# A change to a kernel

A Trainium2 kernel in raw Bass. Each change is traced through the code before it is run; then its result is given, and at the end why.

## The inputs

From the reference program:

~~~python
D_MODEL = 1024
BATCH = 1
SEQ = 512
DEPTH = 2
N_A_LAYERS = DEPTH // 2
N_B_LAYERS = DEPTH - N_A_LAYERS
CONV_WIDTH = 2 * D_MODEL
CONV_KERNEL = 31
N_HEADS = 16
QK_NOPE_DIM = 128
QK_ROPE_DIM = 64
V_HEAD_DIM = 128
KV_LORA_RANK = D_MODEL // 4
Q_LORA_RANK = D_MODEL // 2
ROPE_THETA = 10000.0
Q_BLOCK = 128
LN_EPS = 1e-5
RMS_EPS = 1e-6
MASK_VALUE = -1e30
kernel_name = "yoco_conformer_conv_mla_deepnorm"
_drawn_inputs = setup_inputs
def setup_inputs(seed: int = 0) -> dict:
    key = jax.random.key(seed)
    ks = jax.random.split(key, 20)
    f32 = jnp.float32
    beta = (8.0 * DEPTH) ** -0.25
    E = CONV_WIDTH
    HV = N_HEADS * V_HEAD_DIM
    def dense(k, shape, fan_in, scale=1.0):
        return jax.random.normal(k, shape, f32) * (scale * fan_in ** -0.5)
    def gain(k, shape):
        return 1.0 + 0.02 * jax.random.normal(k, shape, f32)
    def small(k, shape):
        return 0.02 * jax.random.normal(k, shape, f32)
    return {
        "x": jax.random.normal(ks[0], (BATCH, SEQ, D_MODEL), f32),
        "positions": jnp.broadcast_to(jnp.arange(SEQ, dtype=jnp.int32), (BATCH, SEQ)),
        "ln_g": gain(ks[1], (DEPTH, D_MODEL)),
        "ln_b": small(ks[2], (DEPTH, D_MODEL)),
        "a_w_in": dense(ks[3], (N_A_LAYERS, D_MODEL, 3 * E), D_MODEL),
        "a_b_in": small(ks[4], (N_A_LAYERS, 3 * E)),
        "a_conv_w": dense(ks[5], (N_A_LAYERS, CONV_KERNEL, E), CONV_KERNEL),
        "a_conv_b": small(ks[6], (N_A_LAYERS, E)),
        "a_norm_g": gain(ks[7], (N_A_LAYERS, E)),
        "a_norm_b": small(ks[8], (N_A_LAYERS, E)),
        "a_w_out": dense(ks[9], (N_A_LAYERS, E, D_MODEL), E, beta),
        "a_b_out": small(ks[10], (N_A_LAYERS, D_MODEL)),
        "kv_w_down": dense(ks[11], (D_MODEL, KV_LORA_RANK + QK_ROPE_DIM), D_MODEL),
        "kv_norm_g": gain(ks[12], (KV_LORA_RANK,)),
        "kv_w_uk": dense(ks[13], (KV_LORA_RANK, N_HEADS, QK_NOPE_DIM), KV_LORA_RANK),
        "kv_w_uv": dense(ks[14], (KV_LORA_RANK, N_HEADS, V_HEAD_DIM), KV_LORA_RANK),
        "b_w_in": dense(ks[15], (N_B_LAYERS, D_MODEL, Q_LORA_RANK + HV), D_MODEL),
        "b_q_norm_g": gain(ks[16], (N_B_LAYERS, Q_LORA_RANK)),
        "b_w_uq": dense(ks[17], (N_B_LAYERS, Q_LORA_RANK, N_HEADS, QK_NOPE_DIM + QK_ROPE_DIM), Q_LORA_RANK),
        "b_w_out": dense(ks[18], (N_B_LAYERS, HV, D_MODEL), HV, beta),
    }
def setup_inputs(seed=0):
    import zlib
    import numpy as np
    out = dict(_drawn_inputs(seed))
    spreads = {}
    factors = {'a_b_in': 8.0,
     'a_conv_b': 8.0,
     'a_norm_g': 8.0,
     'a_norm_b': 8.0,
     'a_b_out': 4.085,
     'kv_norm_g': 8.0,
     'b_q_norm_g': 8.0}
    for name, (base, spread) in spreads.items():
        noise = np.random.default_rng([zlib.crc32(name.encode()), seed]).standard_normal(out[name].shape)
        drawn = base * np.exp(spread * noise) if base else spread * noise
        out[name] = __import__('jax').numpy.asarray(drawn.astype(out[name].dtype))
    for name, factor in factors.items():
        out[name] = (out[name] * factor).astype(out[name].dtype)
    return out
~~~

## The kernel

This version passes the check below. Parts that the changes do not touch are left out, as marked.

~~~python
from contextlib import ExitStack
import numpy as np
import concourse.bass as bass
from concourse import mybir
F32 = mybir.dt.float32
F32R = mybir.dt.float32r
I32 = mybir.dt.int32
ALU = mybir.AluOpType
ACT = mybir.ActivationFunctionType
P = 128
BANK = 512
DEPTH = 2
D_MODEL = 1024
SEQ = 512
CONV_WIDTH = 2 * D_MODEL
TAPS = 31
PAD = TAPS - 1
N_HEADS = 16
NOPE = 128
ROPE = 64
V_DIM = 128
KV_RANK = D_MODEL // 4
Q_RANK = D_MODEL // 2
ALPHA = (2.0 * DEPTH) ** 0.25
LN_EPS = 1e-5
RMS_EPS = 1e-6
MASK_VALUE = -1e30
MAX_START = -3e38
SM_SCALE = float((NOPE + ROPE) ** -0.5)
ROPE_THETA = 10000.0
KD = D_MODEL // P
CT = CONV_WIDTH // P
RT = SEQ // P
KQ = Q_RANK // P
KV = KV_RANK // P
PAIRS = N_HEADS // 2
HALVES = D_MODEL // BANK
ROUND = 4
ROUNDS = CT // ROUND
CHUNK = KD * P
Z0 = 2 * CT
OUT0 = Z0 + CT
LAT0 = OUT0 + CT
LATENTS = KV + 1 + KQ
ROPE_CHUNK = LAT0 + KV
BZ0 = LAT0 + LATENTS
FIN0 = BZ0 + N_HEADS
RAW_SLOTS = 2
SLOTS = 4
RESIDENT = SLOTS
UK, UV, QN, QR = 0, KV * 2 * NOPE, 2 * KV * 2 * NOPE, 2 * KV * 2 * NOPE + KQ * 2 * NOPE
BUNDLE = QR + KQ * 2 * ROPE
V_BIN = 0
V_CONVB = V_BIN + 3 * CT
V_NG = V_CONVB + CT
V_NB = V_NG + CT
V_KVG = V_NB + CT
V_QG = V_KVG + KV
V_ALL = V_QG + KQ
TWO_PI = 2.0 * np.pi
PI_A = 6.28125
PI_B = float(np.float32(np.floor((TWO_PI - PI_A) * 2.0 ** 20) / 2.0 ** 20))
PI_C = float(np.float32(TWO_PI - PI_A - PI_B))
ROUNDER = 1.5 * 2.0 ** 23
PI_SAFE = 3.1415925
def wait(eng, semaphore, value):
    if not isinstance(value, int) or value > 0:
        eng.wait_ge(semaphore, value)
def trunk_kernel(nc, x, positions, ln_g, ln_b, a_w_in, a_b_in, a_conv_w, a_conv_b, a_norm_g,
# ... lines 70 to 74 left out
    w_out_a = a_w_out.rearrange("a (k p) n -> (a k) p n", p=P)
# ... lines 76 to 81 left out
    with ExitStack() as ctx:
        def sem(name):
            return ctx.enter_context(nc.semaphore(name))
        place = [-(-nc.sbuf_base // 32) * 32]
        def region(words):
            at = place[0]
            place[0] = at + -(-words * 4 // 32) * 32
            assert place[0] <= nc.sbuf_usable_end
            return at
        def at(name, base, offset_words, shape, dtype=F32):
            return nc.alloc_sbuf_tensor_at(name, shape, dtype, offset=base + 4 * offset_words)
        def own(name, shape, dtype=F32):
            words = 1
            for n in shape[1:]:
                words *= n
            return at(name, region(words), 0, shape, dtype)
        TILE = SEQ
# ... lines 99 to 106 left out
        ones = own("ones", [P, P])
# ... lines 108 to 124 left out
        w_raw = [at(f"w_raw{i}", reg_w, i * CHUNK, [P, CHUNK]) for i in range(RAW_SLOTS)]
# ... lines 126 to 134 left out
        var_a = at("var_a", reg_x, 2 * TILE, [P, SEQ])
        std_a = at("std_a", reg_x, 3 * TILE, [P, SEQ])
# ... lines 137 to 148 left out
        acc = at("acc", reg_acc, 0, [P, CT, SEQ])
# ... lines 150 to 152 left out
        g_hi = at("g_hi", reg_u, 0, [P, CT, SEQ], F32R)
        g_lo = at("g_lo", reg_z, 0, [P, CT, SEQ], F32R)
        csum = at("csum", reg_e, 0, [P, SEQ])
        vsum = at("vsum", reg_e, TILE, [P, SEQ])
# ... lines 157 to 193 left out
        fg_hi = [at(f"fg_hi{i}", reg_u, i * TILE, [P, SEQ], F32R) for i in range(4)]
        fg_lo = [at(f"fg_lo{i}", reg_u, (4 + i) * TILE, [P, SEQ], F32R) for i in range(4)]
        bank = [ctx.enter_context(nc.psum_tensor(f"bank{i}", [P, BANK], F32)) for i in range(8)]
        x_landed = [sem(f"x_landed{r}") for r in range(RT)]
        small_landed = sem("small_landed")
        w_landed = [sem(f"w_landed{i}") for i in range(RAW_SLOTS)]
# ... lines 200 to 205 left out
        evacuated = sem("evacuated")
# ... lines 207 to 211 left out
        mean_done, centered, squared, vsum_done, var_done = (
            sem("mean_done"), sem("centered"), sem("squared"), sem("vsum_done"), sem("var_done"))
        var_ready, std_ready, stat_step, rstd_ready = (
            sem("var_ready"), sem("std_ready"), sem("stat_step"), sem("rstd_ready"))
        scaled, silu_done, gated, g_hi_ready, g_lo_ready = (
            sem("scaled"), sem("silu_done"), sem("gated"), sem("g_hi_ready"), sem("g_lo_ready"))
# ... lines 218 to 228 left out
            sem("bundle_landed"), sem("bundle_hi_ready"), sem("bundle_lo_ready"))
        proj_done, proj_hi_ready, proj_lo_ready = sem("proj_done"), sem("proj_hi_ready"), sem("proj_lo_ready")
        q_swapped, rope_step, qr_rotated, qr_hi_ready, qr_lo_ready = (
            sem("q_swapped"), sem("rope_step"), sem("qr_rotated"), sem("qr_hi_ready"), sem("qr_lo_ready"))
        scores_done, masked, neg_top_ready, exp_done, inv_ready, prob_ready = (
            sem("scores_done"), sem("masked"), sem("neg_top_ready"), sem("exp_done"),
            sem("inv_ready"), sem("prob_ready"))
        prob_turned, pt_hi_ready, pt_lo_ready, pv_done, gate_ready = (
            sem("prob_turned"), sem("pt_hi_ready"), sem("pt_lo_ready"), sem("pv_done"), sem("gate_ready"))
        ln_rows_landed = sem("ln_rows_landed")
        stored = sem("stored")
        SMALL_DMAS = 9
        MEAN_AT = 10
        PROJ_BANK = (5, 6, 7, 5, 6, 7, 5)
        SQUARE_STEPS = (2 * KV - 1, 2 * KV - 1 + 2 * KQ - 1)
        def landed_value(c):
            extra = 16 if isinstance(c, int) and c >= ROPE_CHUNK and (c - ROPE_CHUNK) % RAW_SLOTS == 0 else 0
            return 16 * (c // RAW_SLOTS + 1) + extra
        def heads_loop(eng, step):
            with eng.Fori(0, ROUNDS - 1) as g:
                for s in range(1, ROUND + 1):
                    step(g, s)
            for s in range(1, ROUND):
                step(ROUNDS - 1, s)
        block = ctx.enter_context(nc.Block())
        @block.sync
        def _(sp):
            for r in range(RT):
                sp.dma_start(x_in[:, r, :], x_rows[:, r, :]).then_inc(x_landed[r], 16)
                if r == 0:
# ... lines 259 to 267 left out
                    sp.dma_start(pos_int[:], positions.broadcast_to([P, SEQ])).then_inc(small_landed, 16)
            def raw_free(c):
                wait(sp, w_hi_ready, c - RAW_SLOTS + 1)
                wait(sp, w_lo_ready, c - RAW_SLOTS + 1)
            def load_columns(c, slot, source, column, n=P):
                sp.dma_start(w_raw[slot][:].rearrange("p (k m) -> p k m", m=P),
                             source[:, :, bass.ds(column, P)]).then_inc(w_landed[slot], 16)
            def load_value_gate(j):
                for s in range(ROUND):
                    for w in range(2):
                        raw_free(2 * ROUND * j + 2 * s + w)
                        load_columns(None, w, w_in_a, w * CONV_WIDTH + (ROUND * j + s) * P)
            load_value_gate(0)
            with sp.Fori(1, ROUNDS) as j:
                load_value_gate(j)
            with sp.Fori(0, ROUNDS) as j:
                for s in range(ROUND):
                    raw_free(Z0 + ROUND * j + s)
                    load_columns(None, s % 2, w_in_a, 2 * CONV_WIDTH + (ROUND * j + s) * P)
            sp.wait_ge(w_used, OUT0)
            sp.dma_start(res[:], x_rows).then_inc(res_landed, 16)
            sp.dma_start(ln_rows[:, 0, :], ln_g[0:1, :].broadcast_to([P, D_MODEL])).then_inc(res_landed, 16)
            sp.dma_start(ln_rows[:, 1, :], ln_b[0:1, :].broadcast_to([P, D_MODEL])).then_inc(res_landed, 16)
            sp.dma_start(ln_rows[:, 2, :], a_b_out.broadcast_to([P, D_MODEL])).then_inc(res_landed, 16)
            for k in range(CT):
                raw_free(OUT0 + k)
                sp.dma_start(w_raw[k % 2][:], w_out_a[k]).then_inc(w_landed[k % 2], 16)
            if only_a:
                for r in range(RT):
                    sp.wait_ge(row_ready, r + 1)
                    sp.dma_start(out_rows[:, r, :], res[:, r, :]).then_inc(stored, 16)
                sp.wait_ge(stored, 16 * RT)
                return
            for n in range(LATENTS):
                c = LAT0 + n
                raw_free(c)
                if n < KV:
                    load_columns(c, c % 2, w_down, n * P)
                elif n == KV:
                    halves = w_raw[c % 2][:].rearrange("p (k b m) -> p b k m", b=2, m=ROPE)
                    for b in range(2):
                        sp.dma_start(halves[:, b], w_down[:, :, KV_RANK:KV_RANK + ROPE]
                                     ).then_inc(w_landed[c % 2], 16)
                else:
                    load_columns(c, c % 2, w_in_b, (n - KV - 1) * P)
            for i in range(ROUND):
                raw_free(BZ0 + i)
                load_columns(None, (BZ0 + i) % 2, w_in_b, Q_RANK + i * P)
            sp.wait_ge(evacuated, OUT0 + KV + 1)
            for b in range(4):
                sp.dma_start(k_swap[32 * b:32 * b + 32, :], lat[32 * (b ^ 1):32 * (b ^ 1) + 32, KV, :]
# ... lines 319 to 336 left out
            def swap_rotary(p):
                sp.wait_ge(proj_hi_ready, 7 * p + 3)
                for b in range(4):
                    sp.dma_start(qr_swap[32 * b:32 * b + 32, :], qr_raw[32 * (b ^ 1):32 * (b ^ 1) + 32, :]
                                 ).then_inc(q_swapped, 16)
# ... lines 342 to 350 left out
            for k in range(CT):
                c = FIN0 + k
                raw_free(c)
                sp.dma_start(w_raw[c % 2][:], w_out_b[k]).then_inc(w_landed[c % 2], 16)
                if k == 1:
                    sp.wait_ge(pv_done, N_HEADS)
                    sp.dma_start(ln_rows_b[:, 0, :], ln_g[1:2, :].broadcast_to([P, D_MODEL])
                                 ).then_inc(ln_rows_landed, 16)
# ... lines 359 to 377 left out
            def split_lo(c, raw, slot):
                pool.wait_ge(w_hi_ready, c + 1)
                wait(pool, w_used, c - SLOTS + 1)
                nc.gpsimd.tensor_tensor(w_lo[slot][:], w_raw[raw][:], w_hi[slot][:].bitcast(F32),
                                        ALU.subtract).then_inc(w_lo_ready, 1)
            def glu(t, slot):
                pool.wait_ge(evacuated, 2 * t + 2)
                nc.gpsimd.tensor_tensor(u[:, bass.ds(t, 1), PAD:].rearrange("p o n -> p (o n)"), val[slot][:], sig[slot][:],
                                        ALU.mult).then_inc(u_ready, 1)
            def value_gate(j):
                for s in range(ROUND):
                    t = ROUND * j + s
                    for w in range(2):
                        split_lo(2 * t + w, w, (2 * s + w) % SLOTS)
                    if not isinstance(t, int) or t > 0:
                        glu(t - 1, (s - 1) % 2)
                    if not isinstance(j, int) or j > 0:
                        if s < 2:
                            conv_matrices(j, s)
                        if s == 2:
                            conv_input_lo(j)
            def conv_matrices(j, part):
                pool.wait_ge(w_used, 2 * ROUND * j - 1)
                lo, hi = (0, TAPS // 2) if part == 0 else (TAPS // 2, TAPS)
                n = hi - lo
                taps = conv_w_hi[:, bass.ds(j * (ROUND * TAPS) - TAPS + lo, n)].bitcast(F32)
                nc.gpsimd.tensor_tensor(diag_hi[:, lo:hi, :],
                                        ident[:].unsqueeze(1).broadcast_to([P, n, P]),
                                        taps.unsqueeze(2).broadcast_to([P, n, P]),
                                        ALU.mult).then_inc(diag_hi_ready, 1)
            def conv_input_lo(j):
                pool.wait_ge(cu_hi_ready, j)
                nc.gpsimd.tensor_tensor(cu_lo[:], u[:, bass.ds(ROUND * j - 1, 1), :].rearrange("p o n -> p (o n)"),
                                        cu_hi[:].bitcast(F32), ALU.subtract).then_inc(cu_lo_ready, 1)
# ... lines 412 to 424 left out
            def rstd_of_row(n):
                pool.wait_ge(var_row_ready, n + 1)
                nc.gpsimd.tensor_scalar(rstd_row[:, 0:1], mean_var[:, 1:2], LN_EPS, None, ALU.add
                                        ).then_inc(rstd_step, 1)
                pool.wait_ge(rstd_step, n + 1)
                nc.gpsimd.tensor_tensor(rstd_row[:, 1:2], rstd_row[:, 0:1], minus_half[:], ALU.pow
                                        ).then_inc(rstd_row_ready, 1)
            def add_ln_bias(n, r, rows):
                pool.wait_ge(row_scaled, n + 1)
                nc.gpsimd.tensor_tensor(res[:, r, :], res[:, r, :], rows[:, 1, :], ALU.add
                                        ).then_inc(row_ready, 1)
# ... lines 436 to 455 left out
            def split_bundle_lo(p, slot):
                for part, (lo, hi) in enumerate(((0, QN), (QN, BUNDLE))):
                    pool.wait_ge(bundle_hi_ready, 2 * p + part + 1)
                    nc.gpsimd.tensor_tensor(bundle_lo[slot][:, lo:hi], bundle_raw[:, lo:hi],
                                            bundle_hi[slot][:, lo:hi].bitcast(F32), ALU.subtract
                                            ).then_inc(bundle_lo_ready, 1)
            def rotate(p, slot):
                pool.wait_ge(q_swapped, 64 * (p + 1))
                nc.gpsimd.tensor_tensor(qr_raw[:], qr_raw[:], cos[:], ALU.mult).then_inc(rope_step, 1)
                nc.gpsimd.tensor_tensor(qr_swap[:], qr_swap[:], sin[:], ALU.mult).then_inc(rope_step, 1)
                pool.wait_ge(rope_step, 2 * p + 2)
                nc.gpsimd.tensor_tensor(qr_raw[:], qr_raw[:], qr_swap[:], ALU.add).then_inc(qr_rotated, 1)
                pool.wait_ge(qr_hi_ready, p + 1)
                nc.gpsimd.tensor_tensor(qr_lo[slot][:], qr_raw[:], qr_hi[slot][:].bitcast(F32), ALU.subtract
                                        ).then_inc(qr_lo_ready, 1)
# ... lines 471 to 488 left out
        def _(act):
            for q in range(2 * RT):
# ... lines 491 to 495 left out
                if q == 1:
# ... lines 497 to 500 left out
                    nc.scalar.activation(vec[:], bank[5][:, 0:V_ALL], ACT.Copy).then_inc(vec_ready, 1)
            def split_hi(c, raw, slot, landed):
                act.wait_ge(w_landed[raw], landed)
                wait(act, w_used, c - SLOTS + 1)
                nc.scalar.activation(w_hi[slot][:], w_raw[raw][:], ACT.Copy).then_inc(w_hi_ready, 1)
            def keep_value_gate(t, s):
                wait(act, u_ready, t - 1)
                act.wait_ge(w_used, 2 * t + 1)
                nc.scalar.activation(val[s % 2][:], bank[2 * s % 4][:], ACT.Identity,
                                     bias=vec[:, bass.ds(V_BIN + t, 1)]).then_inc(evacuated, 1)
                act.wait_ge(w_used, 2 * t + 2)
                nc.scalar.activation(sig[s % 2][:], bank[(2 * s + 1) % 4][:], ACT.Sigmoid,
                                     bias=vec[:, bass.ds(V_BIN + CT + t, 1)]).then_inc(evacuated, 1)
            def value_gate(j):
                for s in range(ROUND):
# ... lines 516 to 527 left out
            def conv_matrices(j, part):
                if part == 0:
                    act.wait_ge(w_used, 2 * ROUND * j - 1)
                for k in range(*((0, TAPS // 2) if part == 0 else (TAPS // 2, TAPS))):
                    nc.scalar.activation(
                        diag_lo[:, k, :], ident[:], ACT.Copy,
                        scale=conv_w_lo[:, bass.ds(j * (ROUND * TAPS) - TAPS + k, 1)].bitcast(F32)
                    ).then_inc(diag_lo_ready, 1)
            def conv_input_hi(j):
                act.wait_ge(u_ready, ROUND * j)
                nc.scalar.activation(cu_hi[:], u[:, bass.ds(ROUND * j - 1, 1), :].rearrange("p o n -> p (o n)"),
                                     ACT.Copy).then_inc(cu_hi_ready, 1)
            def keep_conv(j):
                act.wait_ge(pe_conv_done, j)
                nc.scalar.activation(acc[:, bass.ds(ROUND * j - 1, 1), :].rearrange("p o n -> p (o n)"), bank[6][:],
                                     ACT.Identity, bias=vec[:, bass.ds(V_CONVB + ROUND * j - 1, 1)]
                                     ).then_inc(pe_conv_kept, 1)
# ... lines 545 to 554 left out
            def keep_z(i):
                act.wait_ge(w_used, Z0 + i + 1)
                nc.scalar.activation(z_a[:, i, :], bank[i % 4][:], ACT.Silu,
                                     bias=vec[:, V_BIN + 2 * CT + i:V_BIN + 2 * CT + i + 1]
                                     ).then_inc(evacuated, 1)
            def z_split(i):
                c = Z0 + i
                split_hi(c, c % 2, c % SLOTS, landed_value(c))
            def square(t):
                act.wait_ge(centered, t + 1)
                wait(act, vsum_done, t - 1)
                nc.scalar.activation(sq[t % 2][:], acc[:, t, :], ACT.Square).then_inc(squared, 1)
            def branch_silu(t):
                act.wait_ge(scaled, t + 1)
                nc.scalar.activation(acc[:, t, :], acc[:, t, :], ACT.Silu,
                                     bias=vec[:, V_NB + t:V_NB + t + 1], scale=vec[:, V_NG + t:V_NG + t + 1]
                                     ).then_inc(silu_done, 1)
            for i in range(CT):
                z_split(i)
                if i == 0:
                    keep_value_gate(CT - 1, CT - 1)
                if i < 2:
                    conv_matrices(ROUNDS, i)
                if i == 2:
                    conv_input_hi(ROUNDS)
                if i == 3:
                    keep_conv(ROUNDS)
                if i >= 3:
                    keep_z(i - 3)
                if MEAN_AT + 2 <= i < MEAN_AT + 6:
                    for t in range(4 * (i - MEAN_AT - 2), 4 * (i - MEAN_AT - 2) + 4):
                        square(t)
            def branch_hi(k):
                act.wait_ge(gated, k + 1)
                nc.scalar.activation(g_hi[:, k, :], acc[:, k, :], ACT.Copy).then_inc(g_hi_ready, 1)
            for i in range(CT - 3, CT):
                keep_z(i)
            for i in range(2):
                split_hi(OUT0 + i, i % 2, i % SLOTS, landed_value(OUT0 + i))
            act.wait_ge(var_ready, 1)
            nc.scalar.activation(std_a[:], var_a[:], ACT.Sqrt).then_inc(std_ready, 1)
            for t in range(CT):
                branch_silu(t)
                if t >= 4 and t < 12:
                    branch_hi(t - 4)
                if t in (6, 9):
                    c = OUT0 + t // 3
                    split_hi(c, c % 2, c % SLOTS, landed_value(c))
            for k in range(CT):
                c = OUT0 + k
                if k >= SLOTS:
                    split_hi(c, c % 2, c % SLOTS, landed_value(c))
                if k < CT - 8:
                    branch_hi(8 + k)
                if 3 <= k < 3 + RT:
                    r = k - 3
                    act.wait_ge(res_landed, 64)
                    nc.scalar.activation(res[:, r, :], res[:, r, :], ACT.Copy, scale=ALPHA
                                         ).then_inc(res_scaled, 1)
            if only_a:
                return
            act.wait_ge(g_lo_ready, CT)
            for q in range(2 * RT):
                r, half = q // 2, q % 2
# ... lines 619 to 625 left out
            def keep_latent(n):
                act.wait_ge(w_used, LAT0 + n + 1)
                nc.scalar.activation(lat[:, n, :], bank[n % 4][:], ACT.Copy).then_inc(evacuated, 1)
            def keep_gate(i):
                act.wait_ge(w_used, BZ0 + i + 1)
                nc.scalar.activation(gate[:, i, :], bank[(LATENTS + i) % 4][:], ACT.Silu).then_inc(evacuated, 1)
            def latent_hi(m, out_ap, in_ap):
                act.wait_ge(lat_scaled, m + 1)
                nc.scalar.activation(out_ap, in_ap, ACT.Copy).then_inc(lat_hi_ready, 1)
            for n in range(2, LATENTS + N_HEADS):
                c = LAT0 + n
# ... lines 637 to 643 left out
                if n == LATENTS + 7:
                    act.wait_ge(b_var_ready, 2)
                    nc.scalar.activation(b_std[:], b_var[:], ACT.Sqrt).then_inc(b_std_ready, 1)
                if n == LATENTS + 10:
                    for k in range(KV):
# ... lines 649 to 655 left out
            def split_bundle_hi(p, slot):
                act.wait_ge(bundle_landed, 96 * (p + 1))
                wait(act, proj_done, 7 * (p - 1))
                for lo, hi in ((0, QN), (QN, BUNDLE)):
                    nc.scalar.activation(bundle_hi[slot][:, lo:hi], bundle_raw[:, lo:hi], ACT.Copy
                                         ).then_inc(bundle_hi_ready, 1)
            def keep_projection(p, e, slot):
                if e == 0:
# ... lines 664 to 669 left out
                    wait(act, qr_lo_ready, p)
                    nc.scalar.activation(qr_raw[:], bank[7][:], ACT.Copy).then_inc(proj_hi_ready, 1)
                for n, tile in ((0, k_hi), (1, q_hi)):
                    act.wait_ge(proj_done, 7 * p + 3 + 2 * e + n + 1)
                    nc.scalar.activation(tile[e][:], bank[PROJ_BANK[3 + 2 * e + n]][:], ACT.Copy
                                         ).then_inc(proj_hi_ready, 1)
            def rotary_hi(p, slot):
                act.wait_ge(qr_rotated, p + 1)
                nc.scalar.activation(qr_hi[slot][:], qr_raw[:], ACT.Copy).then_inc(qr_hi_ready, 1)
            def exps(h):
                act.wait_ge(neg_top_ready, h + 1)
                for b in range(RT):
                    n = (b + 1) * P
                    block_ = prob[:, prob_at[b] * P:prob_at[b] * P + n]
                    nc.scalar.activation(block_, block_, ACT.Exp, bias=neg_top[:, b:b + 1], scale=SM_SCALE,
                                         accum_out=denom[:, b:b + 1]).then_inc(exp_done, 1)
            def transposed_hi(h):
                for b in range(RT):
                    act.wait_ge(prob_turned, RT * h + b + 1)
                    nc.scalar.activation(pt_hi[:, 0:b + 1, b * P:(b + 1) * P],
                                         bank[2 + b % 2][:, 0:(b + 1) * P].rearrange("p (k n) -> p k n", k=b + 1),
                                         ACT.Copy).then_inc(pt_hi_ready, 1)
# ... lines 692 to 721 left out
        def _(dve):
# ... lines 723 to 725 left out
            def chained(instruction):
                instruction.then_inc(table_step, 1)
                steps[0] += 1
                dve.wait_ge(table_step, steps[0])
# ... lines 730 to 754 left out
            DVE_TILES = ROUND - 1
# ... lines 756 to 770 left out
            def add_to_csum(t, n):
                wait(dve, csum_done, n)
                nc.vector.tensor_tensor(csum[:], csum[:], acc[:, bass.ds(t, 1), :].rearrange("p o n -> p (o n)"),
                                        ALU.add).then_inc(csum_done, 1)
            def convolve_round(j):
                convolve(ROUND * j, DVE_TILES, DVE_TILES * TAPS * j)
                for i in range(DVE_TILES):
                    dve.wait_ge(tap_done, DVE_TILES * TAPS * (j + 1) - DVE_TILES + i + 1)
                    add_to_csum(ROUND * j + i, ROUND * j - 1 + i)
                dve.wait_ge(pe_conv_kept, j)
                add_to_csum(ROUND * j - 1, ROUND * j - 1 + DVE_TILES)
# ... lines 782 to 796 left out
            for t in range(CT + 2):
# ... lines 798 to 801 left out
                if t >= 2:
                    dve.wait_ge(squared, t - 1)
                    wait(dve, vsum_done, t - 2)
                    nc.vector.tensor_tensor(vsum[:], vsum[:], sq[t % 2][:], ALU.add).then_inc(vsum_done, 1)
            stat_count = [0]
            def stat(instruction):
                instruction.then_inc(stat_step, 1)
                stat_count[0] += 1
                dve.wait_ge(stat_step, stat_count[0])
            def refined_rstd(var, std, t, rstd, ready):
                stat(nc.vector.reciprocal(rstd, std))
                stat(nc.vector.tensor_tensor(t, rstd, rstd, ALU.mult))
                stat(nc.vector.tensor_tensor(t, t, var, ALU.mult))
                stat(nc.vector.tensor_scalar(t, t, -0.5, 1.5, ALU.mult, ALU.add))
                nc.vector.tensor_tensor(rstd, rstd, t, ALU.mult).then_inc(ready, 1)
            dve.wait_ge(var_done, 1)
            nc.vector.tensor_scalar(var_a[:], bank[7][:], 1.0 / CONV_WIDTH, LN_EPS, ALU.mult, ALU.add
                                    ).then_inc(var_ready, 1)
            dve.wait_ge(std_ready, 1)
            refined_rstd(var_a[:], std_a[:], newton_a[:], rstd_a[:], rstd_ready)
            dve.wait_ge(rstd_ready, 1)
            dve.wait_ge(centered, CT)
            def gate_branch(t):
                dve.wait_ge(silu_done, t + 1)
                dve.wait_ge(evacuated, Z0 + t + 1)
                nc.vector.tensor_tensor(acc[:, t, :], acc[:, t, :], z_a[:, t, :], ALU.mult).then_inc(gated, 1)
            def branch_lo(t):
                dve.wait_ge(g_hi_ready, t + 1)
                nc.vector.tensor_tensor(g_lo[:, t, :], acc[:, t, :], g_hi[:, t, :].bitcast(F32), ALU.subtract
                                        ).then_inc(g_lo_ready, 1)
            for t in range(CT + 8):
                if t < CT:
                    nc.vector.tensor_tensor(acc[:, t, :], acc[:, t, :], rstd_a[:], ALU.mult).then_inc(scaled, 1)
                if 3 <= t < CT + 3:
                    gate_branch(t - 3)
                if t >= 8:
                    branch_lo(t - 8)
            def row_norm(n, r, rows, scale):
                dve.wait_ge(y_done, n + 1)
                for half in range(HALVES):
                    cut = res[:, r, half * BANK:(half + 1) * BANK]
                    nc.vector.scalar_tensor_tensor(out=cut, in0=cut, scalar=scale, in1=bank[2 * r + half][:],
                                                   op0=ALU.mult, op1=ALU.add).then_inc(y_step, 1)
                wait(dve, row_scaled, n)
                for half in range(HALVES):
                    dve.wait_ge(y_step, 5 * n + half + 1)
                    nc.vector.bn_stats(bn[:, half, :], res[:, r, half * BANK:(half + 1) * BANK]
                                       ).then_inc(y_step, 1)
                dve.wait_ge(y_step, 5 * n + 4)
                nc.vector.bn_aggr(mean_var[:], bn[:].rearrange("p a b -> p (a b)")).then_inc(var_row_ready, 1)
                dve.wait_ge(rstd_row_ready, n + 1)
                nc.vector.tensor_scalar(res[:, r, :], res[:, r, :], mean_var[:, 0:1], rstd_row[:, 1:2],
                                        ALU.subtract, ALU.mult).then_inc(y_step, 1)
                dve.wait_ge(y_step, 5 * n + 5)
                nc.vector.tensor_tensor(res[:, r, :], res[:, r, :], rows[:, 0, :], ALU.mult
                                        ).then_inc(row_scaled, 1)
            def turned_lo(q):
                r, half = q // 2, q % 2
                cut = (slice(None), slice(4 * half, 4 * half + 4), slice(r * P, (r + 1) * P))
                dve.wait_ge(ht_hi_ready, q + 1)
                nc.vector.tensor_tensor(ht_lo[cut], bank[q][:].rearrange("p (k n) -> p k n", k=4),
                                        ht_hi[cut].bitcast(F32), ALU.subtract).then_inc(ht_lo_ready, 1)
# ... lines 864 to 874 left out
            def b_next(instruction):
                instruction.then_inc(b_step, 1)
                bcount[0] += 1
                dve.wait_ge(b_step, bcount[0])
            dve.wait_ge(row_ready, RT)
            for which, tiles in ((0, range(KV)), (1, range(KV + 1, LATENTS))):
                for m in tiles:
                    dve.wait_ge(evacuated, OUT0 + m + 1)
                    if m == tiles[0]:
                        b_next(nc.vector.tensor_tensor(b_sum[:, which, :], lat[:, m, :], lat[:, m, :], ALU.mult))
# ... lines 885 to 913 left out
            def mask_scores(h):
                for b in range(RT):
                    n = (b + 1) * P
                    dve.wait_ge(scores_done, RT * h + b + 1)
                    nc.vector.memset(waited[:, b:b + 1], 0.0)
                    nc.vector.tensor_tensor_reduce(prob[:, prob_at[b] * P:prob_at[b] * P + n], bank[b % 2][:, 0:n],
                                                   mask[:, SEQ - n:SEQ], 1.0, MAX_START, ALU.add, ALU.max,
                                                   top[:, b:b + 1]).then_inc(masked, 1)
                dve.wait_ge(masked, RT * h + RT)
                nc.vector.tensor_scalar(neg_top[:], top[:], -SM_SCALE, None, ALU.mult).then_inc(neg_top_ready, 1)
            def normalise(h):
                dve.wait_ge(exp_done, RT * (h + 1))
                nc.vector.reciprocal(inv_denom[:], denom[:]).then_inc(inv_ready, 1)
                dve.wait_ge(inv_ready, h + 1)
                for b in range(RT):
                    block_ = prob[:, prob_at[b] * P:(prob_at[b] + b + 1) * P]
                    nc.vector.tensor_scalar(block_, block_, inv_denom[:, b:b + 1], None, ALU.mult
                                            ).then_inc(prob_ready, 1)
            def projection_lo_pair(p, slot):
                for half in range(2):
                    dve.wait_ge(proj_hi_ready, 7 * p + half + 1)
                    cut = (slice(None), slice(2 * half, 2 * half + 2), slice(None))
                    nc.vector.tensor_tensor(v_lo[slot][cut], bank[5 + half][:].rearrange("p (t n) -> p t n", t=2),
                                            v_hi[slot][cut].bitcast(F32), ALU.subtract).then_inc(proj_lo_ready, 1)
            def projection_lo(p, e):
                for n, (hi, lo) in enumerate(((k_hi, k_lo), (q_hi, q_lo))):
                    dve.wait_ge(proj_hi_ready, 7 * p + 3 + 2 * e + n + 1)
                    nc.vector.tensor_tensor(lo[e][:], bank[PROJ_BANK[3 + 2 * e + n]][:], hi[e][:].bitcast(F32),
                                            ALU.subtract).then_inc(proj_lo_ready, 1)
            def transposed_lo(h):
                for b in range(RT):
                    dve.wait_ge(pt_hi_ready, RT * h + b + 1)
                    cut = (slice(None), slice(0, b + 1), slice(b * P, (b + 1) * P))
                    nc.vector.tensor_tensor(pt_lo[cut], bank[2 + b % 2][:, 0:(b + 1) * P].rearrange(
                        "p (k n) -> p k n", k=b + 1), pt_hi[cut].bitcast(F32), ALU.subtract
                    ).then_inc(pt_lo_ready, 1)
            def gate_head(h):
                dve.wait_ge(pv_done, h + 1)
                tile = gate[:, bass.ds(h, 1), :].rearrange("p o n -> p (o n)")
                nc.vector.tensor_tensor(tile, bank[4][:], tile, ALU.mult).then_inc(gate_ready, 1)
# ... lines 954 to 961 left out
            def head(g, s):
                h = ROUND * g + s
                mask_scores(h)
                gate_head(h - 1)
                last = isinstance(h, int) and h == N_HEADS - 1
                p = 2 * g + (s + 1) // 2
                if not last and s % 2 == 1:
                    projection_lo_pair(p, ((s + 1) // 2) % 2)
                normalise(h)
                if not last:
                    projection_lo(p, (s + 1) % 2)
                transposed_lo(h)
            dve.wait_ge(evacuated, OUT0 + LATENTS + N_HEADS)
            heads_loop(dve, head)
            gate_head(N_HEADS - 1)
            for k in range(CT):
                dve.wait_ge(g_hi_ready, CT + k + 1)
                nc.vector.tensor_tensor(fg_lo[k % 4][:], gate[:, k, :], fg_hi[k % 4][:].bitcast(F32), ALU.subtract
                                        ).then_inc(g_lo_ready, 1)
# ... lines 981 to 984 left out
        def _(pe):
            def product(out_ap, parts, start, stop):
                last = None
                for n, (s_hi, s_lo, m_hi, m_lo) in enumerate(parts):
                    for m, (a, b) in enumerate(((s_lo, m_hi), (s_hi, m_lo), (s_hi, m_hi))):
                        last = nc.tensor.matmul(out_ap, a, b, start=(start and n == 0 and m == 0),
                                                stop=(stop and n == len(parts) - 1 and m == 2))
                return last
            pe.wait_ge(consts_ready, 6)
            for r in range(RT):
# ... lines 995 to 1002 left out
                if r == 0:
# ... lines 1004 to 1008 left out
                    nc.tensor.transpose(bank[5][:, 0:V_ALL], vec_raw[:], ident[0:V_ALL, 0:V_ALL]
                                        ).then_inc(vec_turned, 1)
            def columns(c, slot, out_bank, bank_free, hi, lo):
                pe.wait_ge(w_hi_ready, c + 1)
                pe.wait_ge(w_lo_ready, c + 1)
                wait(pe, evacuated, bank_free)
                parts = [(w_hi[slot][:, k * P:(k + 1) * P], w_lo[slot][:, k * P:(k + 1) * P],
                          hi[:, k, :], lo[:, k, :]) for k in range(KD)]
                product(bank[out_bank][:], parts, True, True).then_inc(w_used, 1)
            def value_gate(j):
                for s in range(ROUND):
                    for w in range(2):
                        c = 2 * ROUND * j + 2 * s + w
                        columns(c, (2 * s + w) % SLOTS, (2 * s + w) % 4, c - 3, xt_hi, xt_lo)
                    if s == 2 and (not isinstance(j, int) or j > 0):
                        convolve(j)
            def convolve(j):
                pe.wait_ge(diag_hi_ready, 2 * j)
                pe.wait_ge(diag_lo_ready, TAPS * j)
                pe.wait_ge(cu_lo_ready, j)
                pe.wait_ge(evacuated, 2 * ROUND * j)
                parts = [(diag_hi[:, k, :], diag_lo[:, k, :], cu_hi[:, k:k + SEQ], cu_lo[:, k:k + SEQ])
                         for k in range(TAPS)]
                product(bank[6][:], parts, True, True).then_inc(pe_conv_done, 1)
            pe.wait_ge(xt_lo_ready, 2 * RT)
            value_gate(0)
            with pe.Fori(1, ROUNDS) as j:
                value_gate(j)
            for i in range(CT):
                if i == 3:
                    convolve(ROUNDS)
                if i == MEAN_AT:
                    pe.wait_ge(csum_done, CT)
                    nc.tensor.matmul(bank[7][:], ones[:], csum[:], start=True, stop=True).then_inc(mean_done, 1)
                columns(Z0 + i, i % SLOTS, i % 4, Z0 + i - 3, xt_hi, xt_lo)
            pe.wait_ge(vsum_done, CT)
            nc.tensor.matmul(bank[7][:], ones[:], vsum[:], start=True, stop=True).then_inc(var_done, 1)
            def output_projection(c0, hi_ready, lo_ready, hi, lo, ring):
                def tile(k, r):
                    c = c0 + k
                    cut = slice(r * P, (r + 1) * P)
                    for half in range(HALVES):
                        cols = slice(half * BANK, (half + 1) * BANK)
                        last = product(bank[2 * r + half][:],
                                       [(hi(k)[:, cut], lo(k)[:, cut], w_hi[c % SLOTS][:, cols], w_lo[c % SLOTS][:, cols])],
                                       k == 0, k == CT - 1)
                    return last
                def arrive(k):
                    pe.wait_ge(w_hi_ready, c0 + k + 1)
                    pe.wait_ge(w_lo_ready, c0 + k + 1)
                    pe.wait_ge(g_lo_ready, ring * CT + k + 1)
                for k in range(CT - RESIDENT):
                    arrive(k)
                    for r in range(RT):
                        last = tile(k, r)
                    last.then_inc(w_used, 1)
                for r in range(RT):
                    for k in range(CT - RESIDENT, CT):
                        if r == 0:
                            arrive(k)
                        last = tile(k, r)
                        if r == RT - 1 and k < CT - 1:
                            last.then_inc(w_used, 1)
                    last.then_inc(y_done, 1)
            pe.wait_ge(evacuated, OUT0)
            pe.wait_ge(var_ready, 1)
            output_projection(OUT0, None, None, lambda k: g_hi[:, k, :], lambda k: g_lo[:, k, :], 0)
            if only_a:
                return
            for q in range(2 * RT):
                r, half = q // 2, q % 2
                pe.wait_ge(row_ready, r + 1)
                for k in range(4):
                    last = nc.tensor.transpose(bank[q][:, k * P:(k + 1) * P],
                                               res[:, r, (4 * half + k) * P:(4 * half + k + 1) * P], ident[:])
                    if q == k == 0:
                        last.then_inc(w_used, 1)
                last.then_inc(h_turned, 1)
            pe.wait_ge(ht_lo_ready, 2 * RT)
# ... lines 1088 to 1090 left out
            def gate_round(j):
                for s in range(ROUND):
                    c = BZ0 + ROUND * j + s
                    columns(c, (BZ0 + s) % SLOTS, (LATENTS + s) % 4,
                            OUT0 + LATENTS + ROUND * j + s - 3, ht_hi, ht_lo)
# ... lines 1096 to 1102 left out
            def project(p, e, slot):
                bh, bl = bundle_hi[slot], bundle_lo[slot]
                if e == 0:
                    wait(pe, bundle_lo_ready, 2 * p + 2)
                    for half in range(2):
                        wait(pe, proj_lo_ready, 6 * p if half == 0 else 6 * p - 2)
                        for t in range(2):
                            cut = slice((2 * half + t) * P, (2 * half + t + 1) * P)
# ... lines 1111 to 1117 left out
                    product(bank[7][:], [(bh[:, cols[k]], bl[:, cols[k]], cq_hi[:, k, :], cq_lo[:, k, :])
                                         for k in range(KQ)], True, True).then_inc(proj_done, 1)
                if e == 0:
                    pe.wait_ge(proj_lo_ready, 6 * p + 1)
# ... lines 1122 to 1124 left out
                product(bank[PROJ_BANK[3 + 2 * e]][:],
                        [(bh[:, cols[k]], bl[:, cols[k]], ckv_hi[:, k, :], ckv_lo[:, k, :]) for k in range(KV)],
                        True, True).then_inc(proj_done, 1)
                pe.wait_ge(proj_lo_ready, 6 * p + (2 if e == 0 else 3))
                cols = [slice(QN + k * 2 * NOPE + e * NOPE, QN + k * 2 * NOPE + (e + 1) * NOPE) for k in range(KQ)]
                product(bank[PROJ_BANK[4 + 2 * e]][:],
                        [(bh[:, cols[k]], bl[:, cols[k]], cq_hi[:, k, :], cq_lo[:, k, :]) for k in range(KQ)],
                        True, True).then_inc(proj_done, 1)
            def scores(h, p, e, slot):
                pe.wait_ge(proj_lo_ready, 6 * p + 4 + 2 * e)
                pe.wait_ge(qr_lo_ready, p + 1)
                half = slice(e * ROPE, (e + 1) * ROPE)
                for b in range(RT):
                    n = (b + 1) * P
                    cut = slice(b * P, n)
                    wait(pe, masked, RT * h + b - 1)
                    product(bank[b % 2][:, 0:n],
                            [(q_hi[e][:, cut], q_lo[e][:, cut], k_hi[e][:, 0:n], k_lo[e][:, 0:n]),
                             (qr_hi[slot][half, cut], qr_lo[slot][half, cut], kr_hi[half, 0:n], kr_lo[half, 0:n])],
                            True, True).then_inc(scores_done, 1)
            def turn(h):
                for b in range(RT):
                    pe.wait_ge(prob_ready, RT * h + b + 1)
                    wait(pe, pt_lo_ready, RT * h + b - 1)
                    for k in range(b + 1):
                        last = nc.tensor.transpose(bank[2 + b % 2][:, k * P:(k + 1) * P],
                                                   prob[:, (prob_at[b] + k) * P:(prob_at[b] + k + 1) * P], ident[:])
                    last.then_inc(prob_turned, 1)
            def attend(h, e, slot):
                pe.wait_ge(pt_lo_ready, RT * (h + 1))
                wait(pe, gate_ready, h)
                cols = slice(e * V_DIM, (e + 1) * V_DIM)
                for k in range(RT):
                    last = product(bank[4][:, k * P:], [(v_hi[slot][:, k, cols], v_lo[slot][:, k, cols],
                                                        pt_hi[:, k, k * P:], pt_lo[:, k, k * P:])],
                                   k == 0, k == RT - 1)
                last.then_inc(pv_done, 1)
            pe.wait_ge(lat_lo_ready, LATENTS)
            pe.wait_ge(b_var_ready, 2)
            pe.wait_ge(evacuated, OUT0 + LATENTS + N_HEADS)
            project(0, 0, 0)
            scores(0, 0, 0, 0)
            project(0, 1, 0)
            turn(0)
            def head(g, s):
                h = ROUND * g + s
                scores(h, 2 * g + s // 2, s % 2, (s // 2) % 2)
                attend(h - 1, (s - 1) % 2, ((s - 1) // 2) % 2)
                if not (isinstance(h, int) and h == N_HEADS - 1):
                    project(2 * g + (s + 1) // 2, (s + 1) % 2, ((s + 1) // 2) % 2)
                turn(h)
            heads_loop(pe, head)
            attend(N_HEADS - 1, (N_HEADS - 1) % 2, ((N_HEADS - 1) // 2) % 2)
            pe.wait_ge(gate_ready, N_HEADS)
            output_projection(FIN0, None, None, lambda k: fg_hi[k % 4], lambda k: fg_lo[k % 4], 1)
INPUTS = ["x", "positions", "ln_g", "ln_b", "a_w_in", "a_b_in", "a_conv_w", "a_conv_b", "a_norm_g",
          "a_norm_b", "a_w_out", "a_b_out", "kv_w_down", "kv_norm_g", "kv_w_uk", "kv_w_uv", "b_w_in",
          "b_q_norm_g", "b_w_uq", "b_w_out"]
def kernel(**inputs):
    import numpy as _np
    import concourse.bacc as _bacc
    from concourse import mybir as _mybir
    from concourse.bass_utils import run_bass_kernel_spmd as _run
    nc = _bacc.Bacc("TRN2", target_bir_lowering=False, num_devices=1)
    arrays = {f"in_{name}_dram": _np.ascontiguousarray(inputs[name]) for name in INPUTS}
    pair = _np.arange(0, ROPE, 2, dtype=_np.float32) / _np.float32(ROPE)
    table = _np.ones((P, 2), _np.float32)
    table[:, 0] = _np.tile(_np.power(_np.float32(ROPE_THETA), -pair), 4)
    table[:, 1] = _np.tile(_np.repeat(_np.array([-1.0, 1.0], _np.float32), ROPE // 2), 2)
    arrays["in_rope_freq_dram"] = table
    args = [nc.dram_tensor(name, a.shape, _mybir.dt.from_np(a.dtype), kind="ExternalInput").ap()
            for name, a in arrays.items()]
    args.append(nc.dram_tensor("out_0_dram", (1, SEQ, D_MODEL), _mybir.dt.float32, kind="ExternalOutput").ap())
# ... lines 1198 to 1200 left out
~~~

## The check

Each version is built for the chip and then run in the instruction-level simulator with its race detector on. The run must end, and the outputs must be finite and agree with the reference within bounds. A version can fail by a data race, a semaphore race, a deadlock, NaN or inf, wrong values, a read of memory that it has not written, or a refusal by the build. The simulator fills memory that was never written with NaN and refuses most reads of bytes that still belong to an earlier tile. The race detector takes semaphore waits and drains, with what follows from them, as order. Queue order serves between TensorE's matmuls and transposes, except in the row-tile case below; on another engine it does not order a compute instruction's write after an earlier compute instruction's read, whatever the distance. It also counts as data races, when nothing orders them, two engines on one PSUM bank and 32-partition quadrant, reads included; two matmuls from different row tiles of one tiling mode into one bank and quadrant; and two Pool instructions in which different Q7 cores both read or both write the same 16 partitions, the cores being counted from each operand's start partition. A wait on an engine's compute instruction covers its earlier compute instructions. Most reads of SBUF or PSUM bytes last written under another tensor's name are refused, padding included.

## Change 1, to the kernel above

~~~diff
--- before.py
+++ after.py
@@ -238,7 +238,7 @@
         ln_rows_landed = sem("ln_rows_landed")
         stored = sem("stored")
         SMALL_DMAS = 9
-        MEAN_AT = 10
+        MEAN_AT, VAR_AT = 4, 9
         PROJ_BANK = (5, 6, 7, 5, 6, 7, 5)
         SQUARE_STEPS = (2 * KV - 1, 2 * KV - 1 + 2 * KQ - 1)
         def landed_value(c):
@@ -284,14 +284,18 @@
                 for s in range(ROUND):
                     raw_free(Z0 + ROUND * j + s)
                     load_columns(None, s % 2, w_in_a, 2 * CONV_WIDTH + (ROUND * j + s) * P)
+            def load_output_a(k):
+                raw_free(OUT0 + k)
+                sp.dma_start(w_raw[k % 2][:], w_out_a[k]).then_inc(w_landed[k % 2], 16)
+            for k in range(RAW_SLOTS):
+                load_output_a(k)
             sp.wait_ge(w_used, OUT0)
             sp.dma_start(res[:], x_rows).then_inc(res_landed, 16)
             sp.dma_start(ln_rows[:, 0, :], ln_g[0:1, :].broadcast_to([P, D_MODEL])).then_inc(res_landed, 16)
             sp.dma_start(ln_rows[:, 1, :], ln_b[0:1, :].broadcast_to([P, D_MODEL])).then_inc(res_landed, 16)
             sp.dma_start(ln_rows[:, 2, :], a_b_out.broadcast_to([P, D_MODEL])).then_inc(res_landed, 16)
-            for k in range(CT):
-                raw_free(OUT0 + k)
-                sp.dma_start(w_raw[k % 2][:], w_out_a[k]).then_inc(w_landed[k % 2], 16)
+            for k in range(RAW_SLOTS, CT):
+                load_output_a(k)
             if only_a:
                 for r in range(RT):
                     sp.wait_ge(row_ready, r + 1)
@@ -569,6 +573,10 @@
                 nc.scalar.activation(acc[:, t, :], acc[:, t, :], ACT.Silu,
                                      bias=vec[:, V_NB + t:V_NB + t + 1], scale=vec[:, V_NG + t:V_NG + t + 1]
                                      ).then_inc(silu_done, 1)
+            def branch_hi(k):
+                act.wait_ge(gated, k + 1)
+                nc.scalar.activation(g_hi[:, k, :], acc[:, k, :], ACT.Copy).then_inc(g_hi_ready, 1)
+            SILU_AT = VAR_AT + 2
             for i in range(CT):
                 z_split(i)
                 if i == 0:
@@ -584,26 +592,20 @@
                 if MEAN_AT + 2 <= i < MEAN_AT + 6:
                     for t in range(4 * (i - MEAN_AT - 2), 4 * (i - MEAN_AT - 2) + 4):
                         square(t)
-            def branch_hi(k):
-                act.wait_ge(gated, k + 1)
-                nc.scalar.activation(g_hi[:, k, :], acc[:, k, :], ACT.Copy).then_inc(g_hi_ready, 1)
+                if i == VAR_AT + 1:
+                    act.wait_ge(var_ready, 1)
+                    nc.scalar.activation(std_a[:], var_a[:], ACT.Sqrt).then_inc(std_ready, 1)
+                if i >= SILU_AT:
+                    for t in range(3 * (i - SILU_AT), CT if i == CT - 1 else 3 * (i - SILU_AT) + 3):
+                        branch_silu(t)
+                if i > SILU_AT:
+                    branch_hi(2 * (i - SILU_AT) - 2)
+                    branch_hi(2 * (i - SILU_AT) - 1)
             for i in range(CT - 3, CT):
                 keep_z(i)
-            for i in range(2):
-                split_hi(OUT0 + i, i % 2, i % SLOTS, landed_value(OUT0 + i))
-            act.wait_ge(var_ready, 1)
-            nc.scalar.activation(std_a[:], var_a[:], ACT.Sqrt).then_inc(std_ready, 1)
-            for t in range(CT):
-                branch_silu(t)
-                if t >= 4 and t < 12:
-                    branch_hi(t - 4)
-                if t in (6, 9):
-                    c = OUT0 + t // 3
-                    split_hi(c, c % 2, c % SLOTS, landed_value(c))
             for k in range(CT):
                 c = OUT0 + k
-                if k >= SLOTS:
-                    split_hi(c, c % 2, c % SLOTS, landed_value(c))
+                split_hi(c, c % 2, c % SLOTS, landed_value(c))
                 if k < CT - 8:
                     branch_hi(8 + k)
                 if 3 <= k < 3 + RT:
@@ -829,13 +831,13 @@
                 dve.wait_ge(g_hi_ready, t + 1)
                 nc.vector.tensor_tensor(g_lo[:, t, :], acc[:, t, :], g_hi[:, t, :].bitcast(F32), ALU.subtract
                                         ).then_inc(g_lo_ready, 1)
-            for t in range(CT + 8):
+            for t in range(CT + 12):
                 if t < CT:
                     nc.vector.tensor_tensor(acc[:, t, :], acc[:, t, :], rstd_a[:], ALU.mult).then_inc(scaled, 1)
                 if 3 <= t < CT + 3:
                     gate_branch(t - 3)
-                if t >= 8:
-                    branch_lo(t - 8)
+                if t >= 12:
+                    branch_lo(t - 12)
             def row_norm(n, r, rows, scale):
                 dve.wait_ge(y_done, n + 1)
                 for half in range(HALVES):
@@ -1040,10 +1042,11 @@
                 if i == MEAN_AT:
                     pe.wait_ge(csum_done, CT)
                     nc.tensor.matmul(bank[7][:], ones[:], csum[:], start=True, stop=True).then_inc(mean_done, 1)
+                if i == VAR_AT:
+                    pe.wait_ge(vsum_done, CT)
+                    nc.tensor.matmul(bank[7][:], ones[:], vsum[:], start=True, stop=True).then_inc(var_done, 1)
                 columns(Z0 + i, i % SLOTS, i % 4, Z0 + i - 3, xt_hi, xt_lo)
-            pe.wait_ge(vsum_done, CT)
-            nc.tensor.matmul(bank[7][:], ones[:], vsum[:], start=True, stop=True).then_inc(var_done, 1)
-            def output_projection(c0, hi_ready, lo_ready, hi, lo, ring):
+            def output_projection(c0, hi, lo, ring, banks_free):
                 def tile(k, r):
                     c = c0 + k
                     cut = slice(r * P, (r + 1) * P)
@@ -1060,6 +1063,8 @@
                 for k in range(CT - RESIDENT):
                     arrive(k)
                     for r in range(RT):
+                        if k == 0 and r in banks_free:
+                            pe.wait_ge(*banks_free[r])
                         last = tile(k, r)
                     last.then_inc(w_used, 1)
                 for r in range(RT):
@@ -1070,9 +1075,8 @@
                         if r == RT - 1 and k < CT - 1:
                             last.then_inc(w_used, 1)
                     last.then_inc(y_done, 1)
-            pe.wait_ge(evacuated, OUT0)
-            pe.wait_ge(var_ready, 1)
-            output_projection(OUT0, None, None, lambda k: g_hi[:, k, :], lambda k: g_lo[:, k, :], 0)
+            output_projection(OUT0, lambda k: g_hi[:, k, :], lambda k: g_lo[:, k, :], 0,
+                              {0: (evacuated, OUT0 - 2), 1: (evacuated, OUT0), 3: (var_ready, 1)})
             if only_a:
                 return
             for q in range(2 * RT):
@@ -1175,8 +1179,8 @@
                 turn(h)
             heads_loop(pe, head)
             attend(N_HEADS - 1, (N_HEADS - 1) % 2, ((N_HEADS - 1) // 2) % 2)
-            pe.wait_ge(gate_ready, N_HEADS)
-            output_projection(FIN0, None, None, lambda k: fg_hi[k % 4], lambda k: fg_lo[k % 4], 1)
+            output_projection(FIN0, lambda k: fg_hi[k % 4], lambda k: fg_lo[k % 4], 1,
+                              {2: (gate_ready, N_HEADS)})
 INPUTS = ["x", "positions", "ln_g", "ln_b", "a_w_in", "a_b_in", "a_conv_w", "a_conv_b", "a_norm_g",
           "a_norm_b", "a_w_out", "a_b_out", "kv_w_down", "kv_norm_g", "kv_w_uk", "kv_w_uv", "b_w_in",
           "b_q_norm_g", "b_w_uq", "b_w_out"]
~~~

### Trace

1. The hunks, in order.
 - Constants: `MEAN_AT, VAR_AT = 4, 9` (was 10).
 - SP: `load_output_a(0)` and `(1)` move ahead of `sp.wait_ge(w_used, OUT0)` and the res loads; `w_raw`, `w_landed`.
 - ACT: `branch_hi` is defined earlier; Sqrt, `branch_silu` and `branch_hi` 0..7 move into the z loop; splits of OUT0..OUT0+3 move into the final k loop. Semaphores: scaled, silu_done, gated, g_hi_ready, std_ready.
 - DVE: `branch_lo` lags by 12 instead of 8; loop length `CT + 12`.
 - PE: the var matmul into bank 7 moves to i = 9.
 - PE: `output_projection` loses two unused arguments and gains `banks_free`, used at both calls.

 Constants: CT = 16, Z0 = 32, OUT0 = 48.

2. SP loads. Does the early load overwrite a raw slot in use? `raw_free(48)` waits for w_hi_ready and w_lo_ready of 47, so c = 46, the last user of slot 0, is split. `raw_free(49)` waits for 48, covering c = 47 in slot 1. ACT had already waited for the previous landing before those splits, so only one load is in flight on each w_landed. The res load still waits for w_used 48, and loads 2..15 follow. SP reaches that wait once ACT and Pool have split c = 47; of w_used, both splits need only 44.

3. PE i = 4: `pe.wait_ge(csum_done, CT)`. Can csum reach 16 without later z work? It needs pe_conv_kept 4, from `keep_conv(ROUNDS)` in ACT i = 3, which needs `convolve(ROUNDS)` at PE i = 3. That needs evacuated 32 (ACT i = 0), diag_lo_ready 124 (ACT i = 0, 1) and cu_hi (ACT i = 2). ACT's split at i = 3 needs only w_used 32. No cycle through the printed waits; the left-out DVE and Pool lines are not guessed at.

4. Squares at ACT i = 6..9, four each. Before them, i = 6 does split c = 38 (w_used 35) and `keep_z(3)` (w_used 36, PE i = 3). `square(t)` waits centered t+1 and vsum_done t-1. DVE at trip t adds sq[t-2] after squared t-1. For t = 2: vsum_done 1 comes from DVE trip 2, needing squared 1. At t = 15: vsum_done 14 comes from DVE trip 15, needing squared 14. Both proceed.

5. PE i = 9 waits vsum_done 16. ACT i = 9 needs w_used 38 for its split and 39 for `keep_z(6)`, both from PE by i = 6; squares 12..15 follow. PE i = 8 needs evacuated 37, given by `keep_z(4)` at ACT i = 7. So var goes out. Bank 7 still held the mean that centering uses: the centerings precede the last vsum add on DVE, and a wait on an engine's compute instruction covers its earlier compute instructions, so the overwrite is ordered. ACT reads and z matmuls remain in banks 0..3.

6. ACT i = 10: split c = 42 needs w_used 39, `keep_z(7)` needs 40, then var_ready. DVE gets var_done from PE i = 9 and writes `var_a`; ACT then writes `std_a`. DVE cannot pass `std_ready` sooner, and no DVE step before it waits on later ACT work.

7. Are `var_a` and `std_a` in reg_x still someone's live bytes while z columns run? The other owners of reg_x are left out. In the passing code res and ln_rows are loaded on w_used 48 alone, unordered with the var_a write, so they do not share those bytes; that wait fits their replacing the xt operands, which then lie outside reg_x. This is indirect evidence only. If val or sig shared it, `glu(15)` is finished through u_ready 16, which `conv_input_hi(ROUNDS)` awaits on ACT, and through the convolution chain into csum for DVE. No printed line gives a clash.

8. Silu counts. SILU_AT = 11: i = 11 does 0..2, i = 12 does 3..5, i = 13 does 6..8, i = 14 does 9..11, i = 15 does `range(12, CT)` = 12..15. All 16 once. `branch_hi` does 0,1 / 2,3 / 4,5 / 6,7 at i = 12..15, and the k loop does 8..15 for k = 0..7. All 16 once.

9. Deadlock between ACT and DVE? DVE trip t issues scaled t+1, then gate t-3, then lo t-12.
 - i = 11: silu 2 needs scaled 3, trip 2, no gate.
 - i = 12: silu 5 needs scaled 6, so trip 4's gate 1 with silu_done 2. `branch_hi(1)` needs gated 2.
 - i = 13: silu 8 needs scaled 9, gates through 4, silu_done 5; 6 exist.
 - i = 14: silu 11 needs gates through 7, silu_done 8; 9 exist.
 - i = 15: silu 15 needs scaled 16, so trip 14: gate 11 with silu_done 12 (silu 11, i = 14) and evacuated 44, while `keep_z(12)` has given 45; `branch_lo(2)` needs g_hi_ready 3, given at i = 13. `branch_hi(7)` needs gated 8.

 With the old lag of 8, trip 14 would have needed g_hi_ready 7, which is not out yet; the lag of 12 avoids that.

10. DVE tail. Trip 16 is gate 13 (evacuated 46) and trip 18 is gate 15 (48), from the `keep_z` calls after the loop, which need only w_used up to 48. Trip 19 is lo 7, g_hi_ready 8. Trip 20 is lo 8, g_hi_ready 9, from ACT k = 0; `branch_hi(8)` needs gated 9, already passed. Trip 27 is lo 15.

11. g_hi in reg_u and g_lo in reg_z while z runs. g_hi(0) comes after the convolutions through csum, mean and gated, so u is no longer read. z_a's placement is left out. With the same shape and base as g_lo, g_lo(t) meets only z_a(t): DVE awaited evacuated Z0+t+1, and g_hi_ready t+1 follows gated t+1, closing the same-engine read before write. `keep_z` 13..15 would write columns not yet touched by lo.

12. ACT k loop: split 48+k needs w_used 45+k; k = 3 needs 48, k = 4 needs 49. PE tile k = 0 needs w_hi 49, g_lo_ready 1 and the banks. k = 15 needs w_used 60, PE k = 11, g_lo_ready 12, from `branch_hi(11)` at ACT k = 3. The res scales at k = 3..6 still follow the same splits as before, so a Pool step keyed to them meets the same order.

13. Banks in the first projection. r = 0 takes banks 0 and 1, last held by z 12 and 13; `keep_z(13)` gives evacuated 46 = OUT0-2. r = 1 takes 2 and 3, z 14 and 15: 48. r = 2 takes 4 and 5, old since the initial transposes. r = 3 takes 6 and 7: bank 6's reader was ordered by csum_done, bank 7's by var_ready. The waits sit before each `tile(0, r)`, and later k follow in queue order.

14. The second call delays gate_ready 16 to r = 2. Banks 0 and 1: DVE's mask reads precede the prob_ready 64 that `turn` awaited. Banks 2 and 3: `attend(15)` awaited pt_lo_ready 64, itself after the ACT reads. Bank 4: `arrive(0)` awaits g_lo_ready 17, a DVE instruction after `gate_head(15)`, and gate_ready 16 is awaited again. Banks 5..7: `scores(15)` awaited proj_lo_ready 48 and qr_lo_ready 8.

15. Operands and arithmetic keep their form; the F32 `ones` matmul is only moved, and each accumulation still starts at k = 0. The riskiest new access is DVE's write of `g_lo` during the z tail, closed by `dve.wait_ge(evacuated, Z0 + t + 1)` and `dve.wait_ge(g_hi_ready, t + 1)`. The remaining doubt is the unseen neighbours of `var_a` in reg_x and the unseen placement of `newton_a` and `rstd_a`, all three now written while z columns run. The forecast is that the version passes.

Verdict before the run: it passes the check (chance of passing: 86 in 100).

### Result

The version passed the check.

## Why change 1 passed

A near version deadlocked:

~~~text
DeadlockException: Deadlock detected!
simulate(): machine quiescent with 13 timeline(s) still parked — deadlock:
  Core 0: DVE waits for ACT, ACT waits for DVE.
  The program has branches, so an instruction said to be still to come may never run.
  Core 0: DVE is stuck at I-4423 (TensorTensor, kernel.py:832): g_hi_ready (Sem147) is 6 and must be >= 7. ACT I-1855 (Activation, kernel.py:578) would add 1, but comes 1 instruction after I-1853, where ACT is stuck; 25 more instructions would add to it.
  Core 0: ACT is stuck at I-1853 (Activation, kernel.py:573): scaled (Sem144) is 15 and must be >= 16. DVE I-4424 (TensorTensor, kernel.py:836) would add 1, but comes 1 instruction after I-44
~~~

From that version to this one:

~~~diff
--- before.py
+++ after.py
@@ -832,11 +832,11 @@
                 nc.vector.tensor_tensor(g_lo[:, t, :], acc[:, t, :], g_hi[:, t, :].bitcast(F32), ALU.subtract
                                         ).then_inc(g_lo_ready, 1)
-            for t in range(CT + 8):
+            for t in range(CT + 12):
                 if t < CT:
                     nc.vector.tensor_tensor(acc[:, t, :], acc[:, t, :], rstd_a[:], ALU.mult).then_inc(scaled, 1)
                 if 3 <= t < CT + 3:
                     gate_branch(t - 3)
-                if t >= 8:
-                    branch_lo(t - 8)
+                if t >= 12:
+                    branch_lo(t - 12)
             def row_norm(n, r, rows, scale):
                 dve.wait_ge(y_done, n + 1)
~~~

ACT now runs the silus inside the z loop and issues few `branch_hi` calls between them, so ACT and DVE wait on each other in turn. The tightest point is ACT at i = 15. By then `branch_hi` 0..5 have been issued, so g_hi_ready is 6, and `branch_silu(15)` waits for scaled 16. `branch_hi(6)` comes only after that silu.

DVE issues scaled 16 at trip 15, after finishing trip 14. With `branch_lo(t - 8)`, trip 14 is `branch_lo(6)` and waits for g_hi_ready 7. That closes the cycle. The message shows exactly this: g_hi_ready "is 6 and must be >= 7", scaled "is 15 and must be >= 16".

With `if t >= 12: branch_lo(t - 12)`, trip 14 asks only for g_hi_ready 3, which `branch_hi(2)` gave at i = 13. Its `gate_branch(11)` needs silu_done 12 and evacuated 44; ACT has given 12 and 45. DVE goes on to trip 15, and the loop end `CT + 12` still covers `branch_lo(15)` at trip 27.

The deciding rule comes from the code: each queue issues in order, so a wait must be met by instructions ahead of any wait of the other engine that only work behind the first wait can meet. The message confirms it for the lag of 8.

The trace in hindsight. The forecast was right. Step 9 decided it: it walked i = 11 to 15 against the DVE trips and stated that the old lag would need g_hi_ready 7 at trip 14, the very wait in the near version's message. Step 7 infers the neighbours of `var_a` in reg_x, step 11 assumes where `z_a` lies, and steps 3, 5 and 13 lean on partly left-out DVE, Pool and early PE lines. The pass settles those placements and orders for the checker; a chip run is not run.

To carry over. When work of one engine is moved inside another loop and two engines feed each other through several semaphores, count at each trip what each has issued before its own next wait, the last trip with its larger batch included, and compare that with the consumer's lag.
